# Two-layer network with convolution mixing, retention, product-key experts and spatial gating

A Trainium2 kernel in raw Bass, and a series of changes to it. Each change is traced through the code, then its result is given.

The kernel keeps the activations of 256 tokens in SBUF as eight tiles of 128 features and passes them through feed-forward, mixer, retention, product-key expert (`peer`) and spatial gating (`sgu`) stages. Weights are fetched by DMA into a ring of `NRAW` = 3 buffers and handed out as high and low parts in `NPAIR` = 4 pairs, and `mm3` multiplies such parts with three matmuls. Each engine has a `Queue`: `do` records an instruction that, unless `mark` is false, adds one to the engine's semaphore on completion, and returns a token of semaphore and count, and `after` turns tokens into waits. PSUM banks rotate through `Slots`, where `take` hands the tokens of a bank's last readers to its next writer. All queues are recorded in Python first and then emitted into one block, one stream per engine.

## The inputs

The reference program's inputs, by name, type and shape:

~~~text
x: float32 [1, 256, 1024]
rel_bias: float32 [32, 4]
ffn1_norm: float32 [2, 1024]
ffn1_w_gate: float32 [2, 1024, 2816]
ffn1_w_up: float32 [2, 1024, 2816]
ffn1_w_down: float32 [2, 2816, 1024]
mix_norm: float32 [2, 1024]
w_in: float32 [2, 1024, 2560]
conv_w: float32 [2, 31, 512]
conv_b: float32 [2, 512]
conv_norm: float32 [2, 512]
q_norm: float32 [2, 64]
k_norm: float32 [2, 64]
lambda_q1: float32 [2, 64]
lambda_k1: float32 [2, 64]
lambda_q2: float32 [2, 64]
lambda_k2: float32 [2, 64]
subln_norm: float32 [2, 128]
w_out: float32 [2, 1024, 1024]
ffn2_norm: float32 [2, 1024]
ffn2_w_gate: float32 [2, 1024, 2816]
ffn2_w_up: float32 [2, 1024, 2816]
ffn2_w_down: float32 [2, 2816, 1024]
c_2: float32 [1, 1024]
positions_2: int32 [1, 256]
norm_mix_2: float32 [2, 1024]
norm_ffn_2: float32 [2, 1024]
ada_w_2: float32 [2, 1024, 6144]
ada_b_2: float32 [2, 6144]
ret_w_in_2: float32 [1, 1024, 6144]
ret_w_out_2: float32 [1, 2048, 1024]
sgu_w_in_2: float32 [1, 1024, 6144]
sgu_b_in_2: float32 [1, 6144]
sgu_ln_g_2: float32 [1, 3072]
sgu_ln_b_2: float32 [1, 3072]
sgu_w_s_2: float32 [1, 8, 128, 128]
sgu_b_s_2: float32 [1, 8, 128]
sgu_w_out_2: float32 [1, 3072, 1024]
peer_w_query_2: float32 [2, 1024, 2048]
peer_sub_keys_2: float32 [2, 8, 2, 128, 128]
peer_u_2: float32 [2, 16384, 1024]
peer_v_2: float32 [2, 16384, 1024]
norm_final_2: float32 [1024]
~~~

## The kernel

This version passes the check below. Parts that the changes do not touch are left out, as marked.

~~~python
import math
import numpy as np
import concourse.bass as bass
from concourse import mybir
from contextlib import ExitStack
FP = mybir.dt.float32
FR = mybir.dt.float32r
HF = mybir.dt.float16
U32 = mybir.dt.uint32
I32 = mybir.dt.int32
ALU = mybir.AluOpType
ACT = mybir.ActivationFunctionType
X = mybir.AxisListType.X
T = 256
D = 1024
KT = 8
L = 2
EPS = 1e-6
BLK = 8
UNIT = BLK * 128
NRAW = 3
NPAIR = 4
NEG = -1e30
NRING = 38
NLATE = 5
COLS = {}
def _col(name, n):
    at = sum(c for _, c in COLS.values())
    COLS[name] = (at, n)
# ... lines 30 to 41 left out
NCOL = sum(c for _, c in COLS.values())
class Queue:
    def __init__(self, sem):
        self.sem, self.count, self.items, self.seen = sem, 0, [], {}
    def wait(self, *tokens):
        for t in tokens:
            if t is None:
                continue
            if isinstance(t, list):
                self.wait(*t)
                continue
            sem, value = t
            if self.seen.get(id(sem), 0) < value:
                self.seen[id(sem)] = value
                self.items.append(lambda e, sem=sem, value=value: e.wait_ge(sem, value))
    def do(self, fn, after=(), mark=True):
        self.wait(*after)
        if not mark:
            self.items.append(fn)
            return None
        self.count += 1
        self.items.append(lambda e: fn(e).then_inc(self.sem, 1))
        return (self.sem, self.count)
    def dma(self, dst, src, sem, value, after=()):
        self.wait(*after)
        self.items.append(lambda e: e.dma_start(dst, src).then_inc(sem, 16))
        return (sem, value)
    def emit(self, e):
        for item in self.items:
            item(e)
class Slots:
    def __init__(self, bufs):
        self.bufs, self.at, self.tokens = bufs, -1, [[] for _ in bufs]
    def take(self):
        self.at = (self.at + 1) % len(self.bufs)
        return self.at, self.bufs[self.at], self.tokens[self.at]
    def free(self, i, *tokens):
        self.tokens[i] = list(tokens)
def build(nc, a, out):
    ctx = ExitStack()
    with ctx:
        def sb(name, shape, dt=FP):
            return ctx.enter_context(nc.sbuf_tensor(name, shape, dt))[:]
        def sem(name):
            return ctx.enter_context(nc.semaphore(name))
# ... lines 87 to 107 left out
        NA = 29000
# ... lines 109 to 119 left out
        psum = [ctx.enter_context(nc.psum_tensor(f"ps{i}", [128, 512], FP))[:] for i in range(8)]
        scratch = nc.dram_tensor("bias_rows", (4, 384), FP, kind="Internal").ap()
        def col(name, l=0):
            c, n = COLS[(name, l)]
            return cols[:, c:c + n]
        A_BIAS = NA - 4 * 384
        class Carve:
            def __init__(self):
                self.at = 0
            def __call__(self, *shape, dt=FP):
                v = place(self.at, *shape, dt=dt)
                n = int(np.prod(shape))
                self.at += (n if dt is not HF else (n + 1) // 2) + 7 & ~7
                return v
        order = []
        def add(src, n, lo="v", n0=0):
            for i in range(n0, n0 + n):
                order.append((src[i], lo))
# ... lines 138 to 175 left out
        def fetch(k, after):
            if k < len(order):
                t_raw[k] = sp.dma(raw_t[:, k % NRAW, :], order[k][0], raw_sems[k % NRAW], 16 * (k // NRAW + 1), after=after)
        class Stream:
            def __init__(self):
                self.chunk, self.half = 0, 0
                self.ready, self.n_split, self.n_used = [], 0, 0
                self.pair_free = [[] for _ in range(NPAIR)]
# ... lines 184 to 205 left out
            def next(self, src):
                while self.n_split - self.n_used < NPAIR and self.chunk < len(order):
                    self.split()
                self.n_used += 1
                hi, low, t, i, at = self.ready.pop(0)
                assert at.tensor.name == src.tensor.name and at.offset == src.offset, (at, src)
                return hi, low, t, i
            def free(self, i, tok):
                self.pair_free[i] = [tok]
        stream = Stream()
        class Blocks:
            def __init__(self, src, n=0):
                self.src, self.n, self.k = src, 2 * n, BLK
            def take(self):
                if self.k == BLK:
                    self.hi, self.lo, self.tok, self.slot = stream.next(self.src[self.n // 2])
                    self.n += 1
                    self.k = 0
                c = slice(self.k * 128, (self.k + 1) * 128)
                self.k += 1
                return self.hi[:, c], self.lo[:, c], self.tok
            def used(self, tok):
                if self.k == BLK:
                    stream.free(self.slot, tok)
            def last(self):
                return self.k == BLK
        banks = Slots(psum[0:6])
        sum_bank = psum[7]
        conv_bank = psum[6]
        def mm(o, lhs, rhs, start, stop, after=(), mark=False, loose=False):
            return pe.do(lambda e: e.matmul(o, lhs, rhs, start=start, stop=stop, **({"skip_group_check": True} if loose else {})),
                         after=after, mark=mark)
        def mm3(o, lhs, rhs, start, stop, after=(), mark=False, loose=False):
            mm(o, lhs[0], rhs[0], start, False, after=after, loose=loose)
            mm(o, lhs[0], rhs[1], False, False, loose=loose)
            return mm(o, lhs[1], rhs[0], False, stop, mark=mark, loose=loose)
# ... lines 242 to 249 left out
        def project_rows(src, n, cols_done, t_h):
            vb = [banks.take() for _ in range(2)]
            for u in range(4):
                hi, lo, tok, slot = stream.next(src[2 * n + u // 2])
                for tt in range(2):
                    ts_ = slice(tt * 128, (tt + 1) * 128)
                    for k in range(2):
                        kk = 2 * u + k
                        c = slice(k * 512, (k + 1) * 512)
                        t = mm3(vb[tt][1], (hh_[:, kk, ts_], hl_[:, kk, ts_]), (hi[:, c], lo[:, c]), kk == 0, kk == 7,
                                after=[tok, t_h[kk], *(vb[tt][2] if kk == 0 else ())], mark=k == 1)
                    if u == 3:
                        banks.free(vb[tt][0], cols_done(tt, vb[tt][1], t))
                stream.free(slot, t)
        def split(hi, lo, src, after, after_hi=()):
            t = act.do(lambda e: e.activation(hi, src, ACT.Copy), after=[*after, *after_hi])
            return dve.do(lambda e: e.tensor_tensor(lo, src, hi.bitcast(FP), ALU.subtract), after=[t])
# ... lines 267 to 280 left out
        t_io = dve.do(lambda e: e.tensor_copy(iota16, iof[:, 128:144]))
        act.wait(t_cols, t_x, t_eps)
        dve.wait(t_cols, t_x, t_eps)
        pe.wait(t_ones, t_id, t_half, t_x)
        pool.wait(t_cols)
        t_lams = [None]
        def lambdas():
# ... lines 288 to 300 left out
        def rstd(r, bank_ap, t_sum, width, after=()):
            t1 = act.do(lambda e: e.activation(r, bank_ap, ACT.Sqrt, scale=1.0 / width, bias=epsc[:, 0:1]),
                        after=[t_sum, *after])
            return dve.do(lambda e: e.reciprocal(r, r), after=[t1]), t1
        state = {"sq": [[], []], "rr": [], "tmp": [[t_io], [], []], "sum_free": [], "conv_free": []}
        def square(m, tok):
            j = m % 2
            return act.do(lambda e: e.activation(sq[:, j, :], x[:, m, :], ACT.Square), after=[tok, *state["sq"][j]])
        def sum_square(m, tok, first, last):
            j = m % 2
            t = mm(sum_bank[:, 0:T], ones, sq[:, j, :], first, last, after=[tok, *(state["sum_free"] if first else ())], mark=True)
            state["sq"][j] = [t]
            if last:
                state["sum"] = t
        def norm(src_toks, gains, shifts=None, dst=None):
            t_r, t_b = rstd(rr, sum_bank[:, 0:T], state["sum"], D, after=state["rr"])
            state["sum_free"] = [t_b]
            toks, t_hi = [], {}
            def lower(m):
                o = tmp_h[:, m % 3, :]
                t = dve.do(lambda e: e.tensor_tensor(hl_[:, m, :], o, hh_[:, m, :].bitcast(FP), ALU.subtract), after=[t_hi[m]])
                state["tmp"][m % 3] = [t]
                toks.append(t)
            for m in range(KT):
                o = tmp_h[:, m % 3, :] if dst is None else dst[:, m, :]
                t = dve.do(lambda e, m=m, o=o: e.scalar_tensor_tensor(o, x[:, m, :], gains[:, m:m + 1], rr, ALU.mult, ALU.mult),
                           after=[t_r, src_toks[m], *(state["tmp"][m % 3] if dst is None else ())])
                state["rr"] = [t]
                if dst is not None:
                    toks.append(t)
                    continue
                if shifts is not None:
                    t = act.do(lambda e, m=m, o=o: e.activation(o, o, ACT.Identity, bias=shifts[:, m:m + 1]), after=[t])
                t_hi[m] = act.do(lambda e, m=m, o=o: e.activation(hh_[:, m, :], o, ACT.Copy), after=[t])
                if m >= 1:
                    lower(m - 1)
            if dst is None:
                lower(KT - 1)
            return toks
        def add_out(blocks, rhs, rhs_toks, t_x, scale):
            toks = []
            for m in range(KT):
# ... lines 343 to 409 left out
        def mixer(l, t_x):
# ... lines 411 to 430 left out
            win = Blocks(a["w_in"][l])
            dve.wait(*arena_free[0])
            act.wait(*arena_free[0])
            pool.wait(*arena_free[0])
            t_pad = dve.do(lambda e: e.memset(u[:, :, 0:30], 0.0))
            cw = col("conv_w", l)
# ... lines 437 to 439 left out
            def tap(k, i):
                return cw[:, k * 4 + i:k * 4 + i + 1]
            def conv_dve(k):
                if k == 0:
                    t_y[0] = dve.do(lambda e: e.tensor_scalar(y[:, 0, :], u[:, 0, 0:T], tap(0, 0), cb[:, 0:1], ALU.mult, ALU.add),
                                    after=[t_u[0], t_pad])
                else:
                    t_y[0] = dve.do(lambda e: e.scalar_tensor_tensor(y[:, 0, :], u[:, 0, k:k + T], tap(k, 0), y[:, 0, :], ALU.mult, ALU.add),
                                    after=[t_y[0]])
# ... lines 449 to 459 left out
            def fill(n_dve, n_pe):
                for k in todo_dve[:n_dve]:
                    conv_dve(k)
                for k in todo_pe[:n_pe]:
                    conv_pe(k)
                del todo_dve[:n_dve], todo_pe[:n_pe]
# ... lines 466 to 487 left out
            def qk_project(i):
                bi, b, fr = banks.take()
                project(win, b[:, 0:T], hk, t_h, after=fr)
                t = project(win, b[:, T:2 * T], hk, t_h)
                sqj = sqa[i].rearrange("p a b -> p (a b)")
                qkb[i] = (bi, b, act.do(lambda e: e.activation(sqj, b, ACT.Square), after=[t]))
# ... lines 494 to 509 left out
            def v_done(tt, b, t):
                t2 = act.do(lambda e: e.activation(v[:, tt, :], b, ACT.Copy), after=[t])
                t_v.append(t2)
                return t2
# ... lines 514 to 541 left out
            def turn(hh):
                bi, b, fr = banks.take()
                pe.wait(t_comb[hh], *fr)
                for z in range(3):
                    t = pe.do(lambda e, z=z: e.transpose(b[:, z * 128:(z + 1) * 128], ac[hh][:, z * 128:(z + 1) * 128], ident), mark=z == 2)
                t_tr[hh] = act.do(lambda e: e.activation(aT[hh % 2], b[:, 0:384], ACT.Copy), after=[t, *t_aT[hh % 2]])
                banks.free(bi, t_tr[hh])
# ... lines 549 to 624 left out
        def modulation(l):
            t = dve.do(lambda e: e.tensor_tensor(mod[:, l, :], mod[:, l, :], col("ada_b_2", l), ALU.add), after=[stream.t_ada])
            for w, (name, c) in enumerate((("norm_mix_2", 8), ("norm_ffn_2", 32))):
                t2 = dve.do(lambda e, w=w, name=name, c=c: e.scalar_tensor_tensor(
                    gs[:, l, 8 * w:8 * w + 8], mod[:, l, c:c + 8], 1.0, col(name, l), ALU.add, ALU.mult), after=[t])
            return t2
        A_TRI = A_BIAS - D - 3 * T
# ... lines 632 to 634 left out
        def rotary_table():
# ... lines 636 to 646 left out
            MAGIC = 12582912.0
# ... lines 648 to 660 left out
        def retention(t_x, t_mod):
# ... lines 662 to 674 left out
            fr0 = list(arena_free[0])
            dve.wait(*fr0)
            act.wait(*fr0)
            t_tri, t_d = t_ret["tri"], t_ret["dm"]
            cs = tri[:, 0:2, :]
# ... lines 680 to 700 left out
                def v_done(tt, b, t, c=c):
                    t2 = act.do(lambda e: e.activation(v[:, tt, c * 512:(c + 1) * 512], b, ACT.Copy), after=[t])
                    t_v.append(t2)
                    return t2
# ... lines 705 to 708 left out
            def gate(n):
                bi, b, fr = banks.take()
                project(wg, b[:, 0:T], hk, t_h, after=fr)
                t = project(wg, b[:, T:2 * T], hk, t_h)
                t = act.do(lambda e: e.activation(sg[:, 2 * n:2 * n + 2, :].rearrange("p a b -> p (a b)"), b, ACT.Silu), after=[t])
                banks.free(bi, t)
                t_g.append(t)
            def scores(hh):
                bi, b, fr = banks.take()
                for kk in range(2):
                    mm(b[:, 0:T], k_[hh][:, kk, 0:128], q[hh][:, kk, :], kk == 0, kk == 1, after=[t_q[hh], *fr])
                for kk in range(2):
                    t = mm(b[:, T:384], k_[hh][:, kk, 128:256], q[hh][:, kk, 128:256], kk == 0, kk == 1, mark=kk == 1)
                t_pw[hh] = dve.do(lambda e: e.tensor_tensor(pw[hh], b[:, 0:384], dm[:, hh, :], ALU.mult), after=[t, t_d])
                banks.free(bi, t_pw[hh])
            def attend(hh):
                yb[hh] = []
                for e2 in range(2):
                    bi, b, fr = banks.take()
                    for z in range(2):
                        c = hh * 512 + (2 * e2 + z) * 128
                        mm(b[:, z * T:(z + 1) * T], v[:, 0, c:c + 128], pw[hh][:, 0:T], True, False, after=[t_pw[hh], *t_v, *fr])
                        t2 = mm(b[:, z * T + 128:(z + 1) * T], v[:, 1, c:c + 128], pw[hh][:, T:384], False, True, mark=z == 1)
                    j = 2 * (hh % 2) + e2
                    t3 = act.do(lambda e, b=b, j=j: e.activation(sqa[j].rearrange("p a b -> p (a b)"), b, ACT.Square), after=[t2, *t_sqa[j]])
                    yb[hh].append((bi, b, t3))
            def finish(hh):
                b2i, b2, fr2 = banks.take()
                for z in range(4):
                    j = 2 * (hh % 2) + z // 2
                    t4 = mm(b2[:, 0:T], ones, sqa[j][:, z % 2, :], z == 0, z == 3, after=[yb[hh][z // 2][2], *(fr2 if z == 0 else ())], mark=z == 3)
                t_sqa[2 * (hh % 2)] = t_sqa[2 * (hh % 2) + 1] = [t4]
                r = rs_[hh % 2]
# ... lines 742 to 744 left out
                for e2 in range(2):
                    o = 4 * hh + 2 * e2
                    tj = tmp[e2][:, 0]
                    t5s.append(dve.do(lambda e, o=o, tj=tj: e.tensor_tensor(tj, sg[:, o:o + 2, :], r.unsqueeze(1).broadcast_to([128, 2, T]), ALU.mult),
                                      after=[t_r, t_g[2 * hh + e2], *t_tmp[e2]]))
                t_rs[hh % 2] = [t5s[-1]]
# ... lines 751 to 758 left out
                    t_tmp[e2] = [t6]
                    t_cat[o] = t_cat[o + 1] = t6
            for n in range(8):
                gate(n)
                if n < 4:
                    scores(n)
                if n % 2 == 1:
                    attend(n // 2)
                if n % 2 == 0 and n >= 2:
                    finish(n // 2 - 1)
            finish(3)
            t_x = add_out(Blocks(a["ret_out"]), [(cat_hi[:, i, :], cat_lo[:, i, :]) for i in range(16)], t_cat, t_x, mod[:, 0, 16:24])
            arena_free[0] = [t_x[-1]]
            return t_x
        def sgu(t_x):
            carve = Carve()
            u = carve(24, T)
            z_hi = place(0, 24, T, dt=FR)
            v_at = carve.at
            v = carve(2, 3072)
            z_lo = place(v_at, 2, 3072, dt=FR)
            wsT = carve(8, 128)
            bs = carve(8, 128)
            bin_ = carve(3072)
            rs = carve(8, 128)
            tb = carve(24, 128)
            zt = [carve(T) for _ in range(3)]
            st = carve(32)
            junk = carve(512)
            fr0 = list(arena_free[0])
            dve.wait(*fr0)
            act.wait(*fr0)
            t_ws = act.dma(wsT, a["sgu_w_s"], sem("s_ws"), 16, after=fr0)
            t_bs = act.dma(bs.rearrange("p a b -> p (a b)"), a["sgu_b_s"].partition_broadcast(128), sem("s_bs"), 16)
            t_bv = act.dma(bin_, a["sgu_b_v"].partition_broadcast(128), sem("s_bv"), 16)
            t_h = norm(t_x, gs[:, 1, 0:8], shifts=mod[:, 1, 0:8])
            t_vv = []
            for c in range(6):
                def v_done(tt, b, t, c=c):
                    sl = v[:, tt, c * 512:(c + 1) * 512]
                    t2 = dve.do(lambda e: e.tensor_tensor(sl, b, bin_[:, c * 512:(c + 1) * 512], ALU.add), after=[t, t_bv])
                    o = tt * 6 + c
                    t_vv.append(act.do(lambda e: e.activation(sl, sl, ACT.Gelu_apprx_tanh, accum_out=st[:, o:o + 1]), after=[t2]))
                    return t2
                project_rows(a["sgu_v"], c, v_done, t_h)
            t_v = t_vv[-1]
            t_vn = []
            for tt in range(2):
                mu = st[:, 12 + tt:13 + tt]
                t = dve.do(lambda e, tt=tt, mu=mu: e.tensor_reduce(mu, st[:, tt * 6:tt * 6 + 6], X, ALU.add), after=[t_v])
                t = dve.do(lambda e, mu=mu: e.tensor_scalar(mu, mu, -1.0 / 3072, None, ALU.mult), after=[t])
                for c in range(6):
                    t1 = act.do(lambda e, tt=tt, c=c, mu=mu: e.activation(junk, v[:, tt, c * 512:(c + 1) * 512], ACT.Square, bias=mu,
                                                                         accum_out=st[:, 16 + tt * 6 + c:17 + tt * 6 + c]), after=[t] + ([t1] if c else []))
                rv = st[:, 28 + tt:29 + tt]
                t = dve.do(lambda e, tt=tt, rv=rv: e.tensor_reduce(rv, st[:, 16 + tt * 6:22 + tt * 6], X, ALU.add), after=[t1])
                t = act.do(lambda e, rv=rv: e.activation(rv, rv, ACT.Sqrt, scale=1.0 / 3072, bias=epsc[:, 0:1]), after=[t])
                t = dve.do(lambda e, rv=rv: e.reciprocal(rv, rv), after=[t])
                t = dve.do(lambda e, tt=tt, rv=rv, mu=mu: e.tensor_scalar(v[:, tt, :], v[:, tt, :], mu, rv, ALU.add, ALU.mult), after=[t])
                t_vn.append(t)
            t_ws = dve.do(lambda e: e.memset(wsT[64:128, :, 0:64], 0.0), after=[t_ws])
            for g in range(2):
                bi, b, fr = banks.take()
                t = mm(b, ones, wsT.rearrange("p a b -> p (a b)")[:, g * 512:(g + 1) * 512], True, True, after=[t_ws, *fr], mark=True)
                t = dve.do(lambda e, g=g, b=b: e.tensor_copy(rs.rearrange("p a b -> p (a b)")[:, g * 512:(g + 1) * 512], b), after=[t])
                banks.free(bi, t)
            for c in range(24):
                t_tb = dve.do(lambda e, c=c: e.scalar_tensor_tensor(tb[:, c, :], rs[:, c // 3, :], col("sgu_ln_b_2")[:, c:c + 1], bs[:, c // 3, :], ALU.mult, ALU.add),
                              after=[t, t_bs])
            wu = Blocks(a["sgu_u"])
            t_u, t_z, t_zt = [], [], [[], [], []]
            def u_tiles(n):
                bi, b, fr = banks.take()
                project(wu, b[:, 0:T], hk, t_h, after=fr)
                t = project(wu, b[:, T:2 * T], hk, t_h)
                for z in range(2):
                    t1 = act.do(lambda e, z=z: e.activation(u[:, 2 * n + z, :], b[:, z * T:(z + 1) * T], ACT.Gelu_apprx_tanh,
                                                            bias=col("sgu_b_in_2")[:, 2 * n + z:2 * n + z + 1]), after=[t])
                banks.free(bi, t1)
                t_u.extend([t1, t1])
            def z_tiles(n):
                two, tz = (2 * n, 2 * n + 1), {}
                for c in two:
                    bi, b, fr = banks.take()
                    for bb in range(2):
                        t = mm(b[:, bb * 128:(bb + 1) * 128], v[:, bb, c * 128:(c + 1) * 128], wsT[:, c // 3, :], True, True,
                               after=[t_vn[bb], *fr], mark=bb == 1)
                    j = c % 3
                    tz[c] = dve.do(lambda e, c=c, j=j, b=b: e.scalar_tensor_tensor(
                        zt[j].rearrange("p (a b) -> p a b", a=2), b[:, 0:T].rearrange("p (a b) -> p a b", a=2), col("sgu_ln_g_2")[:, c:c + 1],
                        tb[:, c, :].unsqueeze(1).broadcast_to([128, 2, 128]), ALU.mult, ALU.add), after=[t, t_tb, *t_zt[j]])
                    banks.free(bi, tz[c])
                for c in two:
                    j = c % 3
                    tz[c] = dve.do(lambda e, c=c, j=j: e.tensor_tensor(zt[j], zt[j], u[:, c, :], ALU.mult), after=[tz[c], t_u[c]])
                for c in two:
                    tz[c] = act.do(lambda e, c=c: e.activation(z_hi[:, c, :], zt[c % 3], ACT.Copy), after=[tz[c]])
                for c in two:
                    j = c % 3
                    t = dve.do(lambda e, c=c, j=j: e.tensor_tensor(z_lo[:, :, c * 128:(c + 1) * 128], zt[j].rearrange("p (a b) -> p a b", a=2),
                                                                   z_hi[:, c, :].bitcast(FP).rearrange("p (a b) -> p a b", a=2), ALU.subtract), after=[tz[c]])
                    t_zt[j] = [t]
                    t_z.append(t)
            for n in range(12):
                u_tiles(n)
                if n >= 5:
                    z_tiles(n - 5)
            for n in range(7, 12):
                z_tiles(n)
            t_x = add_out(Blocks(a["sgu_out"]), [(z_hi[:, c, :].rearrange("p (a b) -> p a b", a=2), z_lo[:, :, c * 128:(c + 1) * 128]) for c in range(24)], t_z, t_x, mod[:, 1, 16:24])
            arena_free[0] = [t_x[-1]]
            return t_x
        s_keys = sem("s_keys")
        def peer(l, t_x):
            fr0 = list(arena_free[0])
            NI = 32
            carve = Carve()
            G = [carve(NI // 2, T) for _ in range(3)]
            scratch_end = carve.at
            R = carve(NRING, T)
            p_hi = [carve(T, dt=FR) for _ in range(4)]
            p_lo = [carve(T, dt=FR) for _ in range(4)]
            jT = carve(T, dt=HF)
            iT = carve(T, dt=HF)
            gp = carve(2, T, dt=HF)
            iot = carve(128, 16, dt=HF)
            Bh = [carve(128, 16, dt=HF) for _ in range(2)]
            eqA = carve(NI, 16, dt=HF)
            Ah = [carve(2, NI, 16, dt=HF) for _ in range(2)]
            carve = Carve()
            keys = carve(16, 128)
            S = [carve(2, 2, 128) for _ in range(2)]
            S2 = [carve(2, 2, 128) for _ in range(2)]
            qT = [carve(2, T) for _ in range(2)]
            vals = [carve(2, 2, 16) for _ in range(2)]
            idx = [carve(16, 16, dt=U32) for _ in range(2)]
            idf = carve(2, 16, 8, dt=HF)
            best = [carve(8, 16) for _ in range(2)]
            pos = [carve(8, 16, dt=U32) for _ in range(2)]
            pa = carve(128, dt=U32)
            paf = carve(16, 8, dt=HF)
            ioa = carve(16, 128, dt=HF)
# ... lines 901 to 906 left out
            assert carve.at <= scratch_end, carve.at
            dve.wait(*fr0)
            act.wait(*fr0)
            t_keys = act.dma(keys, a["peer_keys"][l].rearrange("p (a b) -> p a b", a=16), s_keys, 16 * (l + 1), after=fr0)
            t_ioa = dve.do(lambda e: e.tensor_copy(ioa, iota16.unsqueeze(2).broadcast_to([128, 16, 128])))
            t_iot = dve.do(lambda e: e.tensor_copy(iot, iota.unsqueeze(2).broadcast_to([128, 128, 16])))
            t_h = norm(t_x, gs[:, l, 8:16], shifts=mod[:, l, 24:32])
            wq = Blocks(a["peer_q"][l])
            ub, gb, qb = Slots(psum[0:2]), Slots(psum[2:4]), Slots(psum[4:7])
            for k in range(2):
                ub.free(k, *banks.tokens[k])
                gb.free(k, *banks.tokens[2 + k])
                qb.free(k, *banks.tokens[4 + k])
            qb.free(2, *state["conv_free"])
# ... lines 921 to 923 left out
            def u_pair(n):
                bi, b, fr = ub.take()
                project(wu, b[:, 0:T], hk, t_h, after=fr)
                t = project(wu, b[:, T:2 * T], hk, t_h)
                i = (2 * n) % NRING
                t = act.do(lambda e: e.activation(R[:, i:i + 2, :].rearrange("p a b -> p (a b)"), b, ACT.Gelu_apprx_tanh),
                           after=[t, *t_R[i]])
                ub.free(bi, t)
                t_act[n] = t
            BIG = -3.0e38
            t_q, t_s = [[], []], [[], []]
            n_u = 0
            for n in range(8):
                j = n % 2
                bi, b, fr = qb.take()
                project(wq, b[:, 0:T], hk, t_h, after=fr)
                t = project(wq, b[:, T:2 * T], hk, t_h)
                t = act.do(lambda e, j=j, b=b: e.activation(qT[j].rearrange("p a b -> p (a b)"), b, ACT.Copy), after=[t, *t_q[j]])
                qb.free(bi, t)
                bi, b, fr = qb.take()
                for tt in range(2):
                    for z in range(2):
                        t2 = mm(b[:, (2 * tt + z) * 128:(2 * tt + z + 1) * 128], qT[j][:, z, tt * 128:(tt + 1) * 128], keys[:, 2 * n + z, :], True, True,
                                after=[t_keys, t, *fr], mark=tt == 1 and z == 1)
                t_q[j] = [t2]
                Sj, S2j, vj = S[j], S2[j], vals[j]
                t = act.do(lambda e, Sj=Sj, b=b: e.activation(Sj.rearrange("p a b c -> p (a b c)"), b, ACT.Copy), after=[t2, *t_s[j]])
                qb.free(bi, t)
                four = [(tt, z) for tt in range(2) for z in range(2)]
# ... lines 953 to 958 left out
                for tt, z in four:
                    t1 = dve.do(lambda e, tt=tt, z=z, S2j=S2j, vj=vj: e.max(vj[:, tt, z, 8:16], S2j[:, tt, z, :]), after=[t1])
                for tt, z in four:
                    t1 = dve.do(lambda e, tt=tt, z=z, n=n, S2j=S2j, vj=vj: e.max_index(idx[tt][:, 2 * n + z, 8:16], vj[:, tt, z, 8:16], S2j[:, tt, z, :]), after=[t1])
                for tt in range(2):
                    t1 = dve.do(lambda e, tt=tt, Sj=Sj, vj=vj: e.tensor_tensor(
                        Sj[:, tt].rearrange("p z c -> p (z c)").rearrange("p (a b) -> p a b", a=16),
                        vj[:, tt, 0, :].unsqueeze(2).broadcast_to([128, 16, 16]),
                        vj[:, tt, 1, :].unsqueeze(1).broadcast_to([128, 16, 16]), ALU.add), after=[t1])
                def flat(v, tt):
                    return v[:, tt].rearrange("p z c -> p (z c)")
                for tt in range(2):
                    t2 = dve.do(lambda e, tt=tt, n=n, c=flat(Sj, tt): e.max(best[tt][:, n, 0:8], c), after=[t1])
                for tt in range(2):
                    dve.do(lambda e, tt=tt, n=n, c=flat(Sj, tt): e.max_index(pos[tt][:, n, 0:8], best[tt][:, n, 0:8], c), after=[t2], mark=False)
# ... lines 974 to 986 left out
            for tt in range(2):
                gx = gt[tt]
                t = dve.do(lambda e, tt=tt: e.tensor_tensor(gx8, best[tt], best[tt][:, :, 0:1].broadcast_to([128, 8, 16]), ALU.subtract),
                           after=[t_pos, *t_prev])
                t = act.do(lambda e: e.activation(gx8, gx8, ACT.Exp), after=[t])
                dve.do(lambda e, tt=tt: e.tensor_copy(idf, idx[tt].rearrange("p (h z) a -> p z a h", z=2)), after=[*t_prev], mark=False)
                t2 = dve.do(lambda e: e.tensor_reduce(sm[:, 0:8], gx8, X, ALU.add), after=[t])
                for which in range(2):
                    posf = pos[tt].rearrange("p h k -> p (h k)")
                    if which == 0:
                        t = dve.do(lambda e, posf=posf: e.tensor_scalar(pa, posf, 4, None, ALU.logical_shift_right), after=[t_pos])
                    else:
                        t = dve.do(lambda e, posf=posf: e.tensor_scalar(pa, posf, 15, None, ALU.bitwise_and), after=[t])
                    t = dve.do(lambda e: e.tensor_copy(paf, pa.rearrange("p (h k) -> p k h", h=8)), after=[t])
                    t = dve.do(lambda e: e.tensor_tensor(eq, paf.rearrange("p k h -> p (k h)").unsqueeze(1).broadcast_to([128, 16, 128]), ioa, ALU.is_equal),
                               after=[t, t_ioa])
                    e4 = eq.rearrange("p a (k h) -> p a k h", h=8)
                    t = dve.do(lambda e, which=which, e4=e4: e.tensor_tensor(e4, e4, idf[:, which].unsqueeze(2).broadcast_to([128, 16, 16, 8]), ALU.mult), after=[t])
                    for w in (8, 4, 2):
                        t = dve.do(lambda e, w=w: e.tensor_tensor(eq[:, 0:w], eq[:, 0:w], eq[:, w:2 * w], ALU.add), after=[t])
                    t = dve.do(lambda e, which=which, gx=gx: e.tensor_tensor(gx[:, which, :], eq[:, 0, :], eq[:, 1, :], ALU.add), after=[t])
                    if which == 0:
                        t2 = dve.do(lambda e: e.reciprocal(sm[:, 8:16], sm[:, 0:8]), after=[t2])
                t2 = dve.do(lambda e, gx=gx: e.tensor_tensor(gx[:, 2, :].rearrange("p (k h) -> p h k", h=8), gx8,
                                                             sm[:, 8:16].unsqueeze(2).broadcast_to([128, 8, 16]), ALU.mult), after=[t2])
                t_prev = [t2]
                t_g.append([t, t2])
            for n in range(n_u, NRING // 2 - NLATE):
                u_pair(n)
            for tt in range(2):
                bi, b, fr = gb.take()
                for w in range(3):
                    t = pe.do(lambda e, w=w, b=b, tt=tt: e.transpose(b[:, w * 128:(w + 1) * 128], gt[tt][:, w, :], ident),
                              after=[*t_g[tt], *fr], mark=w == 2)
                sl = slice(tt * 128, (tt + 1) * 128)
                act.do(lambda e, b=b, sl=sl: e.activation(iT[:, sl], b[:, 0:128], ACT.Copy), after=[t])
                act.do(lambda e, b=b, sl=sl: e.activation(jT[:, sl], b[:, 128:256], ACT.Copy))
                t = act.do(lambda e, b=b, sl=sl: e.activation(gT[:, sl], b[:, 256:384], ACT.Copy, scale=32768.0))
                gb.free(bi, t)
            t = dve.do(lambda e: e.tensor_copy(gp[:, 0, :], gT), after=[t])
            t = dve.do(lambda e: e.tensor_tensor(r1, gT, gp[:, 0, :], ALU.subtract), after=[t])
            t_gp = dve.do(lambda e: e.tensor_copy(gp[:, 1, :], r1), after=[t])
            t_bh, t_ah = [[], []], [[], []]
            t_Gfree = [[t_gp] for _ in range(3)]
            t_G = {}
            eq_tok = [[]]
            built = {}
            def g_onehots(qt, gg):
                j = gg % 2
                t0 = gg * 16
                dve.do(lambda e: e.tensor_tensor(Bh[j], jT[:, t0:t0 + 16].unsqueeze(1).broadcast_to([128, 128, 16]), iot, ALU.is_equal),
                       after=[t_gp, t_iot, *t_bh[j]], mark=False)
                t = dve.do(lambda e: e.tensor_tensor(eqA, iT[:, t0:t0 + 16].unsqueeze(1).broadcast_to([128, NI, 16]),
                                                     iot[:, qt * NI:(qt + 1) * NI, :], ALU.is_equal),
                           after=[*eq_tok[0], *t_ah[j]])
                for w in range(2):
                    t1 = dve.do(lambda e, w=w: e.tensor_tensor(Ah[j][:, w], eqA, gp[:, w, t0:t0 + 16].unsqueeze(1).broadcast_to([128, NI, 16]), ALU.mult),
                                after=[t])
                eq_tok[0] = [t1]
                built[qt, gg] = t1
            def g_products(qt, gg):
                j = gg % 2
                t0 = gg * 16
                bi, b, fr = gb.take()
                pe.wait(built[qt, gg], *fr)
                for k in range(16):
                    for w in range(2):
                        t = mm(b[:, k * NI:(k + 1) * NI], Bh[j][:, :, k], Ah[j][:, w, :, k], w == 0, w == 1, mark=(k == 15 and w == 1))
                t_bh[j] = t_ah[j] = [t]
                b3 = b.rearrange("p (t z i) -> p z i t", z=2, i=NI // 2)
                for z in range(2):
                    g = (2 * qt + z) % 3
                    t2 = act.do(lambda e, z=z, g=g: e.activation(G[g][:, :, t0:t0 + 16], b3[:, z], ACT.Copy, scale=1.0 / 32768),
                                after=[t, *t_Gfree[g]])
                    t_G[2 * qt + z] = t2
                gb.free(bi, t2)
            g_onehots(0, 0)
            late = list(range(NRING // 2 - NLATE, NRING // 2))
            for gg in range(16):
                if gg < 15:
                    g_onehots(0, gg + 1)
                if late and gg % 2 == 0:
                    u_pair(late.pop(0))
                g_products(0, gg)
            for n in late:
                u_pair(n)
            acc = psum[4:8]
            NP = 64
            t_p = [[] for _ in range(4)]
            t_ps = {}
            def products(n):
                ir, half, i = (2 * n) % NRING, (2 * n) // 16, (2 * n) % 16
                t = dve.do(lambda e: e.tensor_tensor(R[:, ir:ir + 2, :], R[:, ir:ir + 2, :], G[half % 3][:, i:i + 2, :], ALU.mult),
                           after=[t_act[n], t_G[half]])
                if i == 14:
                    t_Gfree[half % 3] = [t]
                for e2 in range(2):
                    k4 = (2 * n + e2) % 4
                    t_ps[2 * n + e2] = split(p_hi[k4], p_lo[k4], R[:, ir + e2, :], [t, *t_p[k4]])
                t_R[ir] = [t_ps[2 * n + 1]]
            products(0)
            for n in range(NP):
                qt, w16 = n // 16, n % 16
                build = qt < 3 and w16 >= 8
                if build and w16 == 8:
                    g_onehots(qt + 1, 0)
                if n + 1 < NP and not (build and w16 == 15):
                    products(n + 1)
                for e2 in range(2):
                    if build:
                        gg = 2 * (w16 - 8) + e2
                        if gg < 15:
                            g_onehots(qt + 1, gg + 1)
                        g_products(qt + 1, gg)
                    k4 = (2 * n + e2) % 4
                    w_hi, w_lo, tok, slot = stream.next(a["peer_v"][l][n])
                    last = n == NP - 1 and e2 == 1
                    for m in range(8):
                        c = slice(m * 128, (m + 1) * 128)
                        t = mm3(acc[m // 2][:, (m % 2) * T:(m % 2 + 1) * T], (w_hi[:, c], w_lo[:, c]), (p_hi[k4], p_lo[k4]),
                                n == 0 and e2 == 0 and m % 2 == 0, last,
                                after=[tok, t_ps[2 * n + e2], *(acc_free if n == 0 else ())], mark=m == 7, loose=True)
                    t_acc = t
                    stream.free(slot, t)
                    t_p[k4] = [t]
                if build and w16 == 15:
                    products(n + 1)
                if n + NRING // 2 < NP:
                    u_pair(n + NRING // 2)
            toks, mine = [None] * KT, []
            for m in (6, 7, 0, 1, 2, 3, 4, 5):
                toks[m] = dve.do(lambda e, m=m: e.scalar_tensor_tensor(x[:, m, :], acc[m // 2][:, (m % 2) * T:(m % 2 + 1) * T], mod[:, l, 40 + m:41 + m],
                                                                       x[:, m, :], ALU.mult, ALU.add), after=[t_acc, t_x[m]])
                mine.append(m)
            state["sum_free"] = [toks[7]]
            for n, m in enumerate(mine):
                sum_square(m, square(m, toks[m]), n == 0, n == KT - 1)
            for k in range(2):
                banks.free(k, *ub.tokens[k])
                banks.free(2 + k, *gb.tokens[k])
                banks.free(4 + k, toks[5])
            state["conv_free"] = [toks[5]]
# ... lines 1129 to 1134 left out
        for l in range(L):
            t_xs = ffn(l, "ffn1", t_xs, {2: bias_rows, 6: lambdas, 12: bias_tiles} if l == 0 else {})
            t_xs = mixer(l, t_xs)
            t_xs = ffn(l, "ffn2", t_xs, {4: rotary_table} if l == 1 else {})
        for l in range(L):
            t_mod = modulation(l)
        act.wait(t_mod)
        dve.wait(t_mod)
        t_xs = retention(t_xs, t_mod)
        t_xs = peer(0, t_xs)
        t_xs = sgu(t_xs)
        t_xs = peer(1, t_xs)
        fin = place(0, KT, T)
        dve.wait(*arena_free[0])
        t_o = norm(t_xs, col("norm_final_2"), dst=fin)
        s_out = sem("s_out")
        for m in range(KT):
            t = sp.dma(out[:, m, :], fin[:, m, :], s_out, 16 * (m + 1), after=[t_o[m]])
        sp.wait(t, (s_bi, 16))
        block = ctx.enter_context(nc.Block())
        @block.sync
        def _(e):
            sp.emit(e)
        @block.scalar
        def _(e):
            act.emit(e)
        @block.vector
        def _(e):
            dve.emit(e)
        @block.gpsimd
        def _(e):
            pool.emit(e)
        @block.tensor
        def _(e):
            pe.emit(e)
def _bucket(n):
    nf = np.maximum(n, 1).astype(np.float32)
    large = 16 + (np.log(nf / np.float32(16)).astype(np.float32) / np.float32(math.log(128 / 16)) * np.float32(16)).astype(np.int32)
    return np.where(n < 16, n, np.minimum(large, 31))
def kernel(**inputs):
# ... lines 1175 to 1180 left out
    def blocks(w):
        K, M = w.shape
        t = w.reshape(K // 128, 128, M // 128, 128).transpose(2, 0, 1, 3).reshape(-1, 2 * BLK, 128, 128)
        return _np.ascontiguousarray(t.transpose(0, 2, 1, 3)).reshape(-1, 128, 2048)
    def mix(*ws):
        K = ws[0].shape[0]
        t = _np.stack([w.reshape(K, -1, 128) for w in ws], axis=2)
        return t.reshape(K, -1)
    def rows(w):
        n = w.shape[1] // 512
        t = w.reshape(2, 4, 128, n, 512).transpose(3, 0, 2, 1, 4)
        return _np.ascontiguousarray(t).reshape(2 * n, 128, 2048)
    def colv(w):
        return w.reshape(-1, 128).T
    A = {}
    A["x"] = _np.ascontiguousarray(v["x"].reshape(T, KT, 128).transpose(2, 1, 0))
    cols = _np.zeros((128, NCOL), f4)
    def put(name, l, arr):
        c, n = COLS[(name, l)]
        cols[:arr.shape[0], c:c + n] = arr
# ... lines 1201 to 1219 left out
    A["iota"] = _np.tile(_np.concatenate([_np.arange(128), _np.arange(16)]).astype(f4), (128, 1))
# ... lines 1221 to 1266 left out
    for name, arr in A.items():
        arrays[f"in_{name}"] = arr
        aps[name] = nc.dram_tensor(f"in_{name}", arr.shape, _mybir.dt.from_np(arr.dtype), kind="ExternalInput").ap()
    out = nc.dram_tensor("out_0", (128, KT, T), _mybir.dt.float32, kind="ExternalOutput").ap()
# ... lines 1271 to 1275 left out
~~~

## The check

Each version is built for the chip and then run in the instruction-level simulator with its race detector on. The run must end, and the outputs must be finite and agree with the reference within bounds. A version can fail by a data race (a PSUM bank conflict among them), a semaphore race, a deadlock, NaN or inf, wrong values, a read of memory that it has not written, or a refusal by the build. The simulator fills memory that was never written with NaN and refuses most reads of bytes that still belong to an earlier tile.

## Change 1, to the kernel above

~~~diff
--- before.py
+++ after.py
@@ -792,6 +792,15 @@
             t_bs = act.dma(bs.rearrange("p a b -> p (a b)"), a["sgu_b_s"].partition_broadcast(128), sem("s_bs"), 16)
             t_bv = act.dma(bin_, a["sgu_b_v"].partition_broadcast(128), sem("s_bv"), 16)
             t_h = norm(t_x, gs[:, 1, 0:8], shifts=mod[:, 1, 0:8])
+            t_ws = dve.do(lambda e: e.memset(wsT[64:128, :, 0:64], 0.0), after=[t_ws])
+            for g in range(2):
+                bi, b, fr = banks.take()
+                t = mm(b, ones, wsT.rearrange("p a b -> p (a b)")[:, g * 512:(g + 1) * 512], True, True, after=[t_ws, *fr], mark=True)
+                t = dve.do(lambda e, g=g, b=b: e.tensor_copy(rs.rearrange("p a b -> p (a b)")[:, g * 512:(g + 1) * 512], b), after=[t])
+                banks.free(bi, t)
+            for c in range(24):
+                t_tb = dve.do(lambda e, c=c: e.scalar_tensor_tensor(tb[:, c, :], rs[:, c // 3, :], col("sgu_ln_b_2")[:, c:c + 1], bs[:, c // 3, :], ALU.mult, ALU.add),
+                              after=[t, t_bs])
             t_vv = []
             for c in range(6):
                 def v_done(tt, b, t, c=c):
@@ -801,30 +810,25 @@
                     t_vv.append(act.do(lambda e: e.activation(sl, sl, ACT.Gelu_apprx_tanh, accum_out=st[:, o:o + 1]), after=[t2]))
                     return t2
                 project_rows(a["sgu_v"], c, v_done, t_h)
-            t_v = t_vv[-1]
-            t_vn = []
-            for tt in range(2):
-                mu = st[:, 12 + tt:13 + tt]
-                t = dve.do(lambda e, tt=tt, mu=mu: e.tensor_reduce(mu, st[:, tt * 6:tt * 6 + 6], X, ALU.add), after=[t_v])
-                t = dve.do(lambda e, mu=mu: e.tensor_scalar(mu, mu, -1.0 / 3072, None, ALU.mult), after=[t])
-                for c in range(6):
-                    t1 = act.do(lambda e, tt=tt, c=c, mu=mu: e.activation(junk, v[:, tt, c * 512:(c + 1) * 512], ACT.Square, bias=mu,
-                                                                         accum_out=st[:, 16 + tt * 6 + c:17 + tt * 6 + c]), after=[t] + ([t1] if c else []))
-                rv = st[:, 28 + tt:29 + tt]
-                t = dve.do(lambda e, tt=tt, rv=rv: e.tensor_reduce(rv, st[:, 16 + tt * 6:22 + tt * 6], X, ALU.add), after=[t1])
-                t = act.do(lambda e, rv=rv: e.activation(rv, rv, ACT.Sqrt, scale=1.0 / 3072, bias=epsc[:, 0:1]), after=[t])
-                t = dve.do(lambda e, rv=rv: e.reciprocal(rv, rv), after=[t])
-                t = dve.do(lambda e, tt=tt, rv=rv, mu=mu: e.tensor_scalar(v[:, tt, :], v[:, tt, :], mu, rv, ALU.add, ALU.mult), after=[t])
-                t_vn.append(t)
-            t_ws = dve.do(lambda e: e.memset(wsT[64:128, :, 0:64], 0.0), after=[t_ws])
-            for g in range(2):
-                bi, b, fr = banks.take()
-                t = mm(b, ones, wsT.rearrange("p a b -> p (a b)")[:, g * 512:(g + 1) * 512], True, True, after=[t_ws, *fr], mark=True)
-                t = dve.do(lambda e, g=g, b=b: e.tensor_copy(rs.rearrange("p a b -> p (a b)")[:, g * 512:(g + 1) * 512], b), after=[t])
-                banks.free(bi, t)
-            for c in range(24):
-                t_tb = dve.do(lambda e, c=c: e.scalar_tensor_tensor(tb[:, c, :], rs[:, c // 3, :], col("sgu_ln_b_2")[:, c:c + 1], bs[:, c // 3, :], ALU.mult, ALU.add),
-                              after=[t, t_bs])
+            t_vn, t_mu = [None, None], [None, None]
+            t_v, t_sq = t_vv[-1], [None]
+            def ln_mean():
+                for tt in range(2):
+                    mu = st[:, 12 + tt:13 + tt]
+                    t = dve.do(lambda e, tt=tt, mu=mu: e.tensor_reduce(mu, st[:, tt * 6:tt * 6 + 6], X, ALU.add), after=[t_v])
+                    t_mu[tt] = dve.do(lambda e, mu=mu: e.tensor_scalar(mu, mu, -1.0 / 3072, None, ALU.mult), after=[t])
+            def ln_squares(n):
+                tt, c = n // 6, n % 6
+                t_sq[0] = act.do(lambda e: e.activation(junk, v[:, tt, c * 512:(c + 1) * 512], ACT.Square, bias=st[:, 12 + tt:13 + tt],
+                                                        accum_out=st[:, 16 + n:17 + n]), after=[t_mu[tt]] + ([t_sq[0]] if n else []))
+            def ln_scale(tt):
+                mu, rv = st[:, 12 + tt:13 + tt], st[:, 28 + tt:29 + tt]
+                t = dve.do(lambda e: e.tensor_reduce(rv, st[:, 16 + tt * 6:22 + tt * 6], X, ALU.add), after=[t_sq[0]])
+                t = act.do(lambda e: e.activation(rv, rv, ACT.Sqrt, scale=1.0 / 3072, bias=epsc[:, 0:1]), after=[t])
+                t = dve.do(lambda e: e.reciprocal(rv, rv), after=[t])
+                for c in range(3):
+                    sl = v[:, tt, c * 1024:(c + 1) * 1024]
+                    t_vn[tt] = dve.do(lambda e, sl=sl: e.tensor_scalar(sl, sl, mu, rv, ALU.add, ALU.mult), after=[t])
             wu = Blocks(a["sgu_u"])
             t_u, t_z, t_zt = [], [], [[], [], []]
             def u_tiles(n):
@@ -859,8 +863,14 @@
                                                                    z_hi[:, c, :].bitcast(FP).rearrange("p (a b) -> p a b", a=2), ALU.subtract), after=[tz[c]])
                     t_zt[j] = [t]
                     t_z.append(t)
+            ln_mean()
             for n in range(12):
                 u_tiles(n)
+                if n < 4:
+                    for k in range(3):
+                        ln_squares(3 * n + k)
+                if n in (1, 3):
+                    ln_scale(n // 2)
                 if n >= 5:
                     z_tiles(n - 5)
             for n in range(7, 12):
~~~

The change moves the `wsT`, `rs` and `tb` preparation ahead of the `sgu_v` projection and spreads the layer norm over the `u_tiles` loop through `ln_mean`, `ln_squares` and `ln_scale`. Two things are to be checked: whether each `ln_scale` waits for all six squares of its half of `v`, and whether `t_vn` holds the last of three scalings before `z_tiles` reads it.

`ln_squares(n)` writes `st[:, 16 + n:17 + n]` and, for every `n` above 0, waits for `t_sq[0]`, the token of the square before it. The loop calls it three times in each trip with `n < 4`. When `ln_scale(0)` is called at `n` = 1 the token belongs to square 5, and when `ln_scale(1)` is called at `n` = 3 it belongs to square 11. The chain puts squares 0 to 4 and 6 to 10 before those two, so the reduces of `st[:, 16:22]` and `st[:, 22:28]` each see six finished sums, and `v` is scaled only afterwards.

Each `ln_scale` issues three `tensor_scalar` instructions over 1024 columns, and `t_vn[tt]` ends as the third one's token. The Trainium skill's page "PSUM — Partial Sum Buffer" states that the VectorE queue is strict FIFO, so this count includes the first two. `z_tiles(0)` is first called at `n` = 5, after both scalings were recorded, and its matmuls carry `after=[t_vn[bb], *fr]`. They read only scaled columns of `v`.

Verdict: it passes the check.

Result: the version passed the check.

## Change 2, on top of change 1

~~~diff
--- before.py
+++ after.py
@@ -792,15 +792,18 @@
             t_bs = act.dma(bs.rearrange("p a b -> p (a b)"), a["sgu_b_s"].partition_broadcast(128), sem("s_bs"), 16)
             t_bv = act.dma(bin_, a["sgu_b_v"].partition_broadcast(128), sem("s_bv"), 16)
             t_h = norm(t_x, gs[:, 1, 0:8], shifts=mod[:, 1, 0:8])
-            t_ws = dve.do(lambda e: e.memset(wsT[64:128, :, 0:64], 0.0), after=[t_ws])
-            for g in range(2):
-                bi, b, fr = banks.take()
-                t = mm(b, ones, wsT.rearrange("p a b -> p (a b)")[:, g * 512:(g + 1) * 512], True, True, after=[t_ws, *fr], mark=True)
-                t = dve.do(lambda e, g=g, b=b: e.tensor_copy(rs.rearrange("p a b -> p (a b)")[:, g * 512:(g + 1) * 512], b), after=[t])
-                banks.free(bi, t)
-            for c in range(24):
-                t_tb = dve.do(lambda e, c=c: e.scalar_tensor_tensor(tb[:, c, :], rs[:, c // 3, :], col("sgu_ln_b_2")[:, c:c + 1], bs[:, c // 3, :], ALU.mult, ALU.add),
-                              after=[t, t_bs])
+            t_tb = [None]
+            def spatial():
+                t = dve.do(lambda e: e.memset(wsT[64:128, :, 0:64], 0.0), after=[t_ws])
+                t_w = t
+                for g in range(2):
+                    bi, b, fr = banks.take()
+                    t = mm(b, ones, wsT.rearrange("p a b -> p (a b)")[:, g * 512:(g + 1) * 512], True, True, after=[t_w, *fr], mark=True)
+                    t = dve.do(lambda e, g=g, b=b: e.tensor_copy(rs.rearrange("p a b -> p (a b)")[:, g * 512:(g + 1) * 512], b), after=[t])
+                    banks.free(bi, t)
+                for c in range(24):
+                    t_tb[0] = dve.do(lambda e, c=c: e.scalar_tensor_tensor(tb[:, c, :], rs[:, c // 3, :], col("sgu_ln_b_2")[:, c:c + 1], bs[:, c // 3, :], ALU.mult, ALU.add),
+                                  after=[t, t_bs])
             t_vv = []
             for c in range(6):
                 def v_done(tt, b, t, c=c):
@@ -810,6 +813,8 @@
                     t_vv.append(act.do(lambda e: e.activation(sl, sl, ACT.Gelu_apprx_tanh, accum_out=st[:, o:o + 1]), after=[t2]))
                     return t2
                 project_rows(a["sgu_v"], c, v_done, t_h)
+                if c == 1:
+                    spatial()
             t_vn, t_mu = [None, None], [None, None]
             t_v, t_sq = t_vv[-1], [None]
             def ln_mean():
~~~

The change wraps the `wsT`, `rs` and `tb` preparation in `spatial`, calls it after the second `project_rows`, and keeps its last token in the one-element list `t_tb`. Two things are to be checked: whether the wait in `z_tiles` on `t_tb` resolves to the last write of `tb`, and whether the banks that `spatial` takes between projections are released by earlier readers without a cycle.

Inside `spatial` each of the 24 writes of `tb` stores its token in `t_tb[0]`, so the list ends holding the 24th. The call runs at `c == 1` of the projection loop, while `z_tiles` is first called at `n` = 5 of a later loop. There `after=[t, t_tb, *t_zt[j]]` passes the list, and `Queue.wait` meets `isinstance(t, list)` and runs `self.wait(*t)`. The wait is for the 24th write's count, and the vector engine's strict FIFO places the other 23 below that count.

`banks` has six slots. Two `project_rows` calls take and free four, and `spatial` takes the other two. Its matmuls wait for `t_w` and for `fr`, the slot's earlier readers. The only reader of what they write to each bank is the `tensor_copy` whose token goes into `banks.free(bi, t)`; the projections for `c` = 2 and 3 use the first four slots, and `c` = 4 waits for those copies. Every wait here names a token recorded earlier, so the queues form no circle.

Verdict: it passes the check.

Result: the version passed the check.

## Change 3, to the kernel above

~~~diff
--- before.py
+++ after.py
@@ -792,6 +792,15 @@
             t_bs = act.dma(bs.rearrange("p a b -> p (a b)"), a["sgu_b_s"].partition_broadcast(128), sem("s_bs"), 16)
             t_bv = act.dma(bin_, a["sgu_b_v"].partition_broadcast(128), sem("s_bv"), 16)
             t_h = norm(t_x, gs[:, 1, 0:8], shifts=mod[:, 1, 0:8])
+            t_ws = dve.do(lambda e: e.memset(wsT[64:128, :, 0:64], 0.0), after=[t_ws])
+            for g in range(2):
+                bi, b, fr = banks.take()
+                t = mm(b, ones, wsT.rearrange("p a b -> p (a b)")[:, g * 512:(g + 1) * 512], True, True, after=[t_ws, *fr], mark=True)
+                t = dve.do(lambda e, g=g, b=b: e.tensor_copy(rs.rearrange("p a b -> p (a b)")[:, g * 512:(g + 1) * 512], b), after=[t])
+                banks.free(bi, t)
+            for c in range(24):
+                t_tb = dve.do(lambda e, c=c: e.scalar_tensor_tensor(tb[:, c, :], rs[:, c // 3, :], col("sgu_ln_b_2")[:, c:c + 1], bs[:, c // 3, :], ALU.mult, ALU.add),
+                              after=[t, t_bs])
             t_vv = []
             for c in range(6):
                 def v_done(tt, b, t, c=c):
~~~

The change inserts a copy of the `wsT`, `rs` and `tb` preparation before the `sgu_v` projection and leaves the original block after the layer norm in place. Two things are to be checked: whether the second memset of `wsT` is ordered after the first block's matmuls have read it, and whether the second writes of `rs` and `tb` are ordered after their earlier uses and leave the intended values.

The first block rebinds `t_ws` to the token of its memset. Its two matmuls read `wsT` after that token, and each `tensor_copy` into `rs` waits for its matmul through `after=[t]`. Both copies and their waits stand on the vector queue ahead of the second memset. That queue is strict FIFO, so the second memset starts only after both matmuls have finished, and it writes zeros over `wsT[64:128, :, 0:64]`, which is already zero.

The second pair of matmuls waits for the second memset's count, which lies above the first block's two copies and 24 `tb` writes on the same semaphore. The second copies wait for these matmuls, so `rs` is rewritten only after its 24 reads are complete. The second `tb` writes wait for the second copies and `t_bs`. `ones`, `wsT`, `bs` and the column constants are unchanged, so `rs` and `tb` receive the same values again. `t_tb` is rebound to the last of the second 24, and `z_tiles`, the reader of `tb`, waits for it.

Verdict: it passes the check.

Result: the version passed the check.

## Change 4, on top of change 1

~~~diff
--- before.py
+++ after.py
@@ -1086,7 +1086,7 @@
             t_ps = {}
             def products(n):
                 ir, half, i = (2 * n) % NRING, (2 * n) // 16, (2 * n) % 16
-                t = dve.do(lambda e: e.tensor_tensor(R[:, ir:ir + 2, :], R[:, ir:ir + 2, :], G[half % 3][:, i:i + 2, :], ALU.mult),
+                t = dve.do(lambda e: e.scalar_tensor_tensor(R[:, ir:ir + 2, :], G[half % 3][:, i:i + 2, :], 1.0 / 32768, R[:, ir:ir + 2, :], ALU.mult, ALU.mult),
                            after=[t_act[n], t_G[half]])
                 if i == 14:
                     t_Gfree[half % 3] = [t]
~~~

The change replaces the multiply of `R` by `G` in `products` with a `scalar_tensor_tensor` that also multiplies by 1/32768. Two things are to be checked: whether the 32768 applied to `gT` is undone exactly once between `g_products` and `products`, and whether the in-place write of `R` with swapped operands still follows `t_act` and `t_G`.

`gT` is filled with `scale=32768.0`, and `gp` holds that value as two fp16 parts. `g_products` sums the two parts in PSUM with `w == 0, w == 1` as start and stop, and its copy into `G` carries `scale=1.0 / 32768`. `G` therefore already holds the plain gate when `products` reads it. The new instruction computes `G` times `1.0 / 32768` times `R`. One factor of 32768 goes in and two come out, so every product in `R` is 32768 times too small.

The wait list is still `after=[t_act[n], t_G[half]]`, so the activations and the gates are both written before the instruction starts. `R` is now the second tensor operand, over the same slice as the output, and the order of the factors does not change the product. The ordering holds.

The small values pass through `p_hi` and `p_lo` into `acc`, and the closing `scalar_tensor_tensor` adds `mod` times `acc` to `x`. The expert term nearly vanishes from `x` in both `peer` calls, and the output is wrong.

Verdict: it gives wrong values.

Result: the version gave wrong values.

~~~text
output 0 (1, 256, 1024): relative error 6.050e-01 (under 2e-2 is asked for); farthest at (0, 35, 570): 5.146435260772705 for -1.4397978782653809
~~~

## Change 5, on top of change 1

~~~diff
--- before.py
+++ after.py
@@ -1056,20 +1056,23 @@
                 built[qt, gg] = t1
             def g_products(qt, gg):
                 j = gg % 2
-                t0 = gg * 16
-                bi, b, fr = gb.take()
-                pe.wait(built[qt, gg], *fr)
-                for k in range(16):
-                    for w in range(2):
-                        t = mm(b[:, k * NI:(k + 1) * NI], Bh[j][:, :, k], Ah[j][:, w, :, k], w == 0, w == 1, mark=(k == 15 and w == 1))
+                pe.wait(built[qt, gg])
+                for h in range(2):
+                    t0 = gg * 16 + h * 8
+                    bi, b, fr = gb.take()
+                    pe.wait(*fr)
+                    for k in range(8):
+                        t = mm(b[:, k * 2 * NI:(k + 1) * 2 * NI], Bh[j][:, :, 8 * h + k], Ah[j][:, :, :, 8 * h + k], True, True, mark=k == 7)
+                    b5 = b.rearrange("p (t w z i) -> p w z i t", w=2, z=2, i=NI // 2)
+                    for z in range(2):
+                        g = (2 * qt + z) % 3
+                        t1 = act.do(lambda e, z=z, g=g, b5=b5, t0=t0: e.activation(G[g][:, :, t0:t0 + 8], b5[:, 0, z], ACT.Copy), after=[t, *t_Gfree[g]])
+                    for z in range(2):
+                        g = (2 * qt + z) % 3
+                        t2 = dve.do(lambda e, z=z, g=g, b5=b5, t0=t0: e.tensor_tensor(G[g][:, :, t0:t0 + 8], G[g][:, :, t0:t0 + 8], b5[:, 1, z], ALU.add), after=[t1])
+                        t_G[2 * qt + z] = t2
+                    gb.free(bi, t2)
                 t_bh[j] = t_ah[j] = [t]
-                b3 = b.rearrange("p (t z i) -> p z i t", z=2, i=NI // 2)
-                for z in range(2):
-                    g = (2 * qt + z) % 3
-                    t2 = act.do(lambda e, z=z, g=g: e.activation(G[g][:, :, t0:t0 + 16], b3[:, z], ACT.Copy, scale=1.0 / 32768),
-                                after=[t, *t_Gfree[g]])
-                    t_G[2 * qt + z] = t2
-                gb.free(bi, t2)
             g_onehots(0, 0)
             late = list(range(NRING // 2 - NLATE, NRING // 2))
             for gg in range(16):
@@ -1086,7 +1089,7 @@
             t_ps = {}
             def products(n):
                 ir, half, i = (2 * n) % NRING, (2 * n) // 16, (2 * n) % 16
-                t = dve.do(lambda e: e.tensor_tensor(R[:, ir:ir + 2, :], R[:, ir:ir + 2, :], G[half % 3][:, i:i + 2, :], ALU.mult),
+                t = dve.do(lambda e: e.scalar_tensor_tensor(R[:, ir:ir + 2, :], G[half % 3][:, i:i + 2, :], 1.0 / 32768, R[:, ir:ir + 2, :], ALU.mult, ALU.mult),
                            after=[t_act[n], t_G[half]])
                 if i == 14:
                     t_Gfree[half % 3] = [t]
~~~

The change gives the two `gp` parts separate columns in `g_products`, handles sixteen tokens as two bank-sized halves, adds the parts on the vector engine, and moves the 1/32768 scale into `products`. Two things are to be checked: whether the matmul column order matches the `b5` view and fits one bank, and whether `t_G` and `gb.free` cover every access to `G` and the bank.

Each matmul for token `k` writes `b[:, k * 2 * NI:(k + 1) * 2 * NI]`, 64 columns with `NI` = 32, ordered by part `w` and then by 32 rows. Eight tokens fill 512 fp32 columns, exactly one 2 KiB bank. The view `"p (t w z i) -> p w z i t"` puts an element at column 64t + 32w + 16z + i, the same order. All use `True, True`; the Trainium skill's page "PSUM — Partial Sum Buffer" says a first matmul clears written bits and not data, so the disjoint slices survive.

Both scalar-engine copies are issued before either add, and `t1` is then the token of the copy with `z` = 1. The scalar queue is strict FIFO, so each add starts after both copies have read the bank and written `G`. `t_G` holds the adds' tokens, which `products` waits for. `gb.free(bi, t2)` holds the second add, the last read of that half's sums in the bank. `G` now stays scaled by 32768, and the `1.0 / 32768` in `products` removes that factor once.

Verdict: it passes the check.

Result: the version passed the check.

## Change 6, on top of change 5

~~~diff
--- before.py
+++ after.py
@@ -1067,8 +1067,6 @@
                     for z in range(2):
                         g = (2 * qt + z) % 3
                         t1 = act.do(lambda e, z=z, g=g, b5=b5, t0=t0: e.activation(G[g][:, :, t0:t0 + 8], b5[:, 0, z], ACT.Copy), after=[t, *t_Gfree[g]])
-                    for z in range(2):
-                        g = (2 * qt + z) % 3
                         t2 = dve.do(lambda e, z=z, g=g, b5=b5, t0=t0: e.tensor_tensor(G[g][:, :, t0:t0 + 8], G[g][:, :, t0:t0 + 8], b5[:, 1, z], ALU.add), after=[t1])
                         t_G[2 * qt + z] = t2
                     gb.free(bi, t2)
~~~

The change merges the two `z` loops in `g_products`, so that each scalar-engine copy into `G` is followed at once by its vector-engine add. Two things are to be checked: whether each add waits for the copy that wrote its own slice of `G`, and whether scalar-engine and vector-engine reads of one `gb` bank are kept from colliding as the check requires.

For each `z` the loop records a scalar-engine copy into `G[g][:, :, t0:t0 + 8]` and then a vector-engine add on the same slice with `after=[t1]`. `t1` is the token of that trip's own copy. If the copy for `z` = 0 has count s, the first add waits for s and the second for s + 1, so each slice of `G` is written before its add reads it.

The copy for `z` = 1 waits only for `t`, the matmuls, and for `t_Gfree[g]`, an older token. Nothing makes it wait for the first add, and the first add does not wait for s + 1. Once s is reached, the scalar engine may read columns 64t + 16 to 64t + 31 while the vector engine reads 64t + 32 to 64t + 47 of the same `gb` bank, both on partitions 0 to 127.

The Trainium skill's page "PSUM — Partial Sum Buffer" counts two reads by different engines in one bank and quadrant as a collision, even at disjoint columns. This is an unordered bank conflict, and on the chip colliding readers mostly get wrong data.

Verdict: it fails with a data race.

Result: the version failed with a data race.

~~~text
PsumBankConflict: PSUM bank conflict (core 0): DVE READ(ps2) and the earlier Activation READ(ps2) both use PSUM bank 2, partitions 0-31, and nothing orders them: the earlier instruction is Activation instruction #1098 and engine DVE is only synchronized with Activation instructions through #1097. Two engines may not access one 2048-byte PSUM bank within the same 32-partition quadrant at the same time, reads included and whether or not their bytes overlap (here partitions 0-127 on Activation and 0-127 on DVE): the bank is one single-ported RAM per partition and the hardware does not arbitrate. On trn2 the NEFF runs to completion and NRT reports TRAINIUM_NC_ERROR_TYPE_PSUM_COLLISION (NRT_EXEC_COMPLETED_WITH_ERR, code 1004), a colliding read can return corrupted data and a colliding Activation or DVE write is mostly dropped; measured for every pairing of a PE write, an Activation read or write and a DVE read or write in one block, clean across quadrants and across banks. Order the two with a semaphore wait, or put them on different banks. (neuron-cc's scheduler fences such pairs, in a pass concourse does not run; Tile serializes the accesses to each PSUM bank.)
[cut]
~~~
